# A change to a kernel

A Trainium2 kernel in Tile. Each change is traced through the code before it is run; then its result is given, and at the end why.

## The reference

~~~python
import jax, jax.numpy as jnp
from jax import lax
import numpy as np
D_MODEL = 2048
BATCH = 1
SEQ = 512
DEPTH = 1
DEC_BATCH = 1
DEC_SEQ = 256
PAST_LEN = 128
MIX_WIDTH = D_MODEL
F_WIDTH = MIX_WIDTH // 2
F_GROUPS = 8
F_CH = F_WIDTH // F_GROUPS
A_WIDTH = MIX_WIDTH - F_WIDTH
HEAD_DIM = 64
N_Q_HEADS = A_WIDTH // HEAD_DIM
N_KV_HEADS = 4
GQA_GROUP = N_Q_HEADS // N_KV_HEADS
KV_WIDTH = N_KV_HEADS * HEAD_DIM
IN_WIDTH = F_WIDTH + A_WIDTH + 2 * KV_WIDTH
WINDOW = 128
BLOCK = 128
ROPE_THETA = 10000.0
D_FF = 4 * D_MODEL
EPS = 1e-6
NEG_INF = -1e30
kernel_name = "hymba_fnet_swa_encoder"
def rmsnorm(x, g):
    xf = x.astype(jnp.float32)
    y = xf * lax.rsqrt(jnp.mean(xf * xf, axis=-1, keepdims=True) + EPS)
    return (y * g.astype(jnp.float32)).astype(x.dtype)
def rope_tables(seq_len):
    inv_freq = 1.0 / (ROPE_THETA ** (jnp.arange(0, HEAD_DIM, 2, dtype=jnp.float32) / HEAD_DIM))
    pos = jnp.arange(seq_len, dtype=jnp.float32)
    ang = pos[:, None] * inv_freq[None, :]
    ang = jnp.concatenate([ang, ang], axis=-1)
    return jnp.cos(ang), jnp.sin(ang)
def apply_rope(x, cos, sin):
    half = HEAD_DIM // 2
    x1, x2 = x[..., :half], x[..., half:]
    rot = jnp.concatenate([-x2, x1], axis=-1)
    c = cos[None, :, None, :].astype(x.dtype)
    s = sin[None, :, None, :].astype(x.dtype)
    return x * c + rot * s
def fourier_mix(zf, w_f):
    spec = jnp.fft.fft2(zf.astype(jnp.float32), axes=(1, 3), norm='ortho')
    re = spec.real.astype(zf.dtype)
    return jnp.einsum('bsgc,gcd->bsgd', re, w_f)
def window_attention(q, k, v, sink):
    B, S = q.shape[0], q.shape[1]
    nb = S // BLOCK
    qb = q.reshape(B, nb, BLOCK, N_KV_HEADS, GQA_GROUP, HEAD_DIM)
    pad = ((0, 0), (BLOCK, BLOCK), (0, 0), (0, 0))
    kp = jnp.pad(k, pad).reshape(B, nb + 2, BLOCK, N_KV_HEADS, HEAD_DIM)
    vp = jnp.pad(v, pad).reshape(B, nb + 2, BLOCK, N_KV_HEADS, HEAD_DIM)
    kb = jnp.concatenate([kp[:, :-2], kp[:, 1:-1], kp[:, 2:]], axis=2)
    vb = jnp.concatenate([vp[:, :-2], vp[:, 1:-1], vp[:, 2:]], axis=2)
    scale = HEAD_DIM ** -0.5
    s = jnp.einsum('bnqhgd,bnkhd->bnhgqk', qb, kb).astype(jnp.float32) * scale
    blk = jnp.arange(nb)[:, None] * BLOCK
    qpos = blk + jnp.arange(BLOCK)[None, :]
    kpos = blk - BLOCK + jnp.arange(3 * BLOCK)[None, :]
    valid = (jnp.abs(qpos[:, :, None] - kpos[:, None, :]) <= WINDOW) \
        & (kpos >= 0)[:, None, :] & (kpos < S)[:, None, :]
    s = jnp.where(valid[None, :, None, None, :, :], s, NEG_INF)
    sink_l = sink.astype(jnp.float32).reshape(N_KV_HEADS, GQA_GROUP)[None, None, :, :, None, None]
    m = jnp.maximum(jnp.max(s, axis=-1, keepdims=True), sink_l)
    p = jnp.exp(s - m)
    p = p / (jnp.sum(p, axis=-1, keepdims=True) + jnp.exp(sink_l - m))
    o = jnp.einsum('bnhgqk,bnkhd->bnqhgd', p.astype(v.dtype), vb)
    return o.reshape(B, S, N_Q_HEADS, HEAD_DIM)
def hybrid_layer(x, ln_mix_g, w_in, w_fourier, attn_sink, out_norm_fourier_g,
                 out_norm_attn_g, w_out, ln_mlp_g, w_up, w_down):
    B, S, _ = x.shape
    h = rmsnorm(x, ln_mix_g)
    z = h @ w_in
    o1 = F_WIDTH
    o2 = o1 + A_WIDTH
    o3 = o2 + KV_WIDTH
    zf = z[..., :o1].reshape(B, S, F_GROUPS, F_CH)
    q = z[..., o1:o2].reshape(B, S, N_Q_HEADS, HEAD_DIM)
    k = z[..., o2:o3].reshape(B, S, N_KV_HEADS, HEAD_DIM)
    v = z[..., o3:].reshape(B, S, N_KV_HEADS, HEAD_DIM)
    of = fourier_mix(zf, w_fourier).reshape(B, S, F_WIDTH)
    cos, sin = rope_tables(S)
    q = apply_rope(q, cos, sin)
    k = apply_rope(k, cos, sin)
    oa = window_attention(q, k, v, attn_sink).reshape(B, S, A_WIDTH)
    mixed = jnp.concatenate([rmsnorm(of, out_norm_fourier_g), rmsnorm(oa, out_norm_attn_g)], axis=-1)
    x = x + mixed @ w_out
    h = rmsnorm(x, ln_mlp_g)
    u = jax.nn.relu(h @ w_up)
    x = x + (u * u) @ w_down
    return x
def setup_inputs(seed: int = 0) -> dict:
    key = jax.random.key(seed)
    ks = jax.random.split(key, 16)
    f32 = jnp.float32
    nrm = lambda k, shape, s: jax.random.normal(k, shape, f32) * s
    return {
        'x_prompt': nrm(ks[0], (BATCH, SEQ, D_MODEL), 1.0),
        'x_sample': nrm(ks[1], (DEC_BATCH, DEC_SEQ, D_MODEL), 1.0),
        'ln_mix_g': 1.0 + nrm(ks[2], (DEPTH, D_MODEL), 0.02),
        'w_in': nrm(ks[3], (DEPTH, D_MODEL, IN_WIDTH), D_MODEL ** -0.5),
        'w_fourier': nrm(ks[4], (DEPTH, F_GROUPS, F_CH, F_CH), F_CH ** -0.5),
        'attn_sink': nrm(ks[5], (DEPTH, N_Q_HEADS), 0.5),
        'out_norm_fourier_g': 1.0 + nrm(ks[6], (DEPTH, F_WIDTH), 0.02),
        'out_norm_attn_g': 1.0 + nrm(ks[7], (DEPTH, A_WIDTH), 0.02),
        'w_out': nrm(ks[8], (DEPTH, MIX_WIDTH, D_MODEL), MIX_WIDTH ** -0.5),
        'ln_mlp_g': 1.0 + nrm(ks[9], (DEPTH, D_MODEL), 0.02),
        'w_up': nrm(ks[10], (DEPTH, D_MODEL, D_FF), D_MODEL ** -0.5),
        'w_down': nrm(ks[11], (DEPTH, D_FF, D_MODEL), D_FF ** -0.5),
        'ln_final_g': 1.0 + nrm(ks[12], (D_MODEL,), 0.02),
    }
def trunk(x, ln_mix_g, w_in, w_fourier, attn_sink, out_norm_fourier_g,
          out_norm_attn_g, w_out, ln_mlp_g, w_up, w_down, ln_final_g):
    for l in range(DEPTH):
        x = hybrid_layer(x, ln_mix_g[l], w_in[l], w_fourier[l], attn_sink[l],
                         out_norm_fourier_g[l], out_norm_attn_g[l], w_out[l],
                         ln_mlp_g[l], w_up[l], w_down[l])
    return rmsnorm(x, ln_final_g)
def reference(x_prompt, x_sample, ln_mix_g, w_in, w_fourier, attn_sink,
              out_norm_fourier_g, out_norm_attn_g, w_out, ln_mlp_g, w_up,
              w_down, ln_final_g):
    y_prompt = trunk(x_prompt, ln_mix_g, w_in, w_fourier, attn_sink, out_norm_fourier_g,
                     out_norm_attn_g, w_out, ln_mlp_g, w_up, w_down, ln_final_g)
    y_sample = trunk(x_sample, ln_mix_g, w_in, w_fourier, attn_sink, out_norm_fourier_g,
                     out_norm_attn_g, w_out, ln_mlp_g, w_up, w_down, ln_final_g)
    return (y_prompt, y_sample)
_drawn_inputs = setup_inputs
def setup_inputs(seed=0):
    import zlib
    import numpy as np
    out = dict(_drawn_inputs(seed))
    spreads = {}
    factors = {'attn_sink': 8.0,
     'out_norm_fourier_g': 5.141,
     'out_norm_attn_g': 5.351,
     'ln_mlp_g': 3.671,
     'ln_final_g': 2.914}
    for name, (base, spread) in spreads.items():
        noise = np.random.default_rng([zlib.crc32(name.encode()), seed]).standard_normal(out[name].shape)
        drawn = base * np.exp(spread * noise) if base else spread * noise
        out[name] = __import__('jax').numpy.asarray(drawn.astype(out[name].dtype))
    for name, factor in factors.items():
        out[name] = (out[name] * factor).astype(out[name].dtype)
    return out
~~~

## The kernel

This version passes the check below. Parts that the changes do not touch are left out, as marked.

~~~python
import heapq
import math
from contextlib import ExitStack
import numpy as np
import concourse.bass as bass
import concourse.tile as tile
from concourse import mybir
from concourse._compat import with_exitstack
F32 = mybir.dt.float32
F32R = mybir.dt.float32r
BF16 = mybir.dt.bfloat16
AF = mybir.ActivationFunctionType
ALU = mybir.AluOpType
AX = mybir.AxisListType
PSUM = bass.MemoryType.PSUM
DRAM = bass.MemoryType.DRAM
P = 128
D = 2048
SEQ = 512
DSEQ = 256
T = SEQ + DSEQ
NM = T // P
# ... lines 23 to 27 left out
NKV = 4
# ... lines 29 to 31 left out
HALF = T // 2
NEG = -1e30
@with_exitstack
def hybrid_encoder(ctx: ExitStack, tc: tile.TileContext, a: dict):
# ... lines 36 to 40 left out
    wpool = ctx.enter_context(tc.tile_pool(name="wpool", bufs=1))
# ... lines 42 to 49 left out
    def stat(name, w=NM):
        return cpool.tile([P, w], F32, tag=name, name=name)
    def split(hi, lo, src, scale=None):
        if scale is None:
            nc.scalar.activation(hi, src, AF.Copy)
            nc.vector.tensor_tensor(out=lo, in0=src, in1=f32(hi), op=ALU.subtract)
        else:
            nc.scalar.activation(hi, src, AF.Copy, scale=scale)
            nc.vector.scalar_tensor_tensor(
                out=lo, in0=src, scalar=scale, in1=f32(hi), op0=ALU.mult, op1=ALU.subtract
# ... lines 60 to 64 left out
    def wsplit(raw, g=None):
        hi = wpool.tile(raw.shape, F32R, tag="wh", name="wh", bufs=4)
        lo = wpool.tile(raw.shape, F32R, tag="wl", name="wl", bufs=4)
        if g is None:
            split(hi[:], lo[:], raw[:])
        else:
            for i in range(raw.shape[1]):
                split(hi[:, i, :], lo[:, i, :], raw[:, i, :], g(i))
        return hi, lo
# ... lines 74 to 88 left out
    zf_d = [dpool.tile([P, T], F32, tag=f"zf{i}", name=f"zf{i}") for i in range(FG)]
    zs_d = [dpool.tile([2 * P, T], F32, tag=f"zs{i}", name=f"zs{i}") for i in range(2)]
    kr_d = dpool.tile([4 * P, T], F32, tag="k", name="k")
    qr_d = [[dpool.tile([2 * P, T], F32, tag=f"q{c}{i}", name=f"q{c}{i}") for c in "hl"] for i in range(NKV)]
    of_d = dpool.tile([FG * P, T], F32, tag="of", name="ofd")
    oa_d = [dpool.tile([NH * HD, P], F32, tag=f"oa{i}", name=f"oad{i}") for i in range(NM)]
    y1_d = [[dpool.tile([P, 512], F32, tag=f"y1_{m}_{n}", name=f"y1_{m}_{n}") for n in range(4)] for m in range(NM)]
    x1_d = [[dpool.tile([P, 512], F32, tag=f"x1_{m}_{n}", name=f"x1_{m}_{n}") for n in range(4)] for m in range(NM)]
    w1_d = {x: [[dpool.tile([P, 4, 256], F32, tag=f"{x}{g}{e}", name=f"{x}{g}{e}") for e in range(2)] for g in range(2)] for x in ("s1", "s2")}
    b11_d = [dpool.tile([P, 8, HALF], F32, tag=f"b11{o}", name=f"b11{o}") for o in "hl"]
    s_d = [[dpool.tile([P, 2, HALF], F32, tag=f"s{i}_{j}", name=f"sd{i}_{j}") for j in range(NFF // 4)] for i in range(7)]
# ... lines 100 to 102 left out
    ssx, ssy = stat("ssx", NM * 4), stat("ssy", NM * 4)
# ... lines 104 to 106 left out
    def scale_rows(tmp_pool, ps, g, bufs=None):
# ... lines 108 to 111 left out
    def transpose_scale_split(ps, tmp_pool, src, g, hi, lo, bufs=None):
        transpose4(ps, src)
        split(hi, lo, scale_rows(tmp_pool, ps, g, bufs)[:])
# ... lines 115 to 148 left out
    vhl = vp.tile([P, NM, NKV, 2, HD], F32R, tag="vhl", name="vhl")
    edge(vp)
    kctx = ExitStack()
    with ExitStack() as ph:
        hp = ph.enter_context(tc.tile_pool(name="hp", bufs=1, reuse_waits="tile"))
        pp = ph.enter_context(tc.tile_pool(name="pp1", bufs=4, space=PSUM))
        xr = [[hp.tile([P, 8, HALF], F32, tag=f"xr{k}{t}", name=f"xr{k}{t}") for t in range(2)] for k in range(2)]
        xs = [hp.tile([P, 2, 8, HALF], F32R, tag=f"xs{i}", name=f"xs{i}") for i in range(2)]
        rb = hp.tile([P, T], F32, tag="rb", name="rb")
# ... lines 158 to 163 left out
        def load7(n):
# ... lines 165 to 168 left out
            for i, x in enumerate(terms7.get(s, (s,))[:2]):
# ... lines 170 to 203 left out
        def product7(n):
# ... lines 205 to 208 left out
            if e == 0 and opens:
                for r in range(2):
                    ps7[bank, g, r] = pp.tile([P, 512], F32, **(dict(tag="f", bufs=4) if bank == "Y" and 2 * g + r < 4 else dict(tag="ps", bufs=4)), name="p7")
# ... lines 212 to 242 left out
        def xsum(out, x, y, e):
            nc.vector.tensor_tensor(out=part(out, e), in0=part(x, e), in1=part(y, e), op=ALU.subtract)
        def xhigh(hi, x, e):
            nc.scalar.activation(part(hi, e), part(x, e), AF.Copy)
        def xlow(lo, x, hi, e):
            nc.vector.tensor_tensor(out=part(lo, e), in0=part(x, e), in1=f32(part(hi, e)), op=ALU.subtract)
        (b11, b12), (b21, b22) = [[x[:] for x in row] for row in xr]
# ... lines 250 to 253 left out
        def difference(e):
            fx["d"] = hq["p"].tile([P, 4, HALF], F32, tag="d7", name="d7")[:]
            xsum(fx["d"], b22, b12, e)
# ... lines 257 to 265 left out
        def step(at, n, fn):
            at.setdefault(n, []).append(fn)
        for e in range(2):
            step(high_at, e, lambda e=e: xhigh(h1, b11, e))
            step(low_at, e, lambda e=e: xlow(l1, b11, h1, e))
            step(low_at, 2 + e, lambda e=e: xsum(b11, b22, b11, e))
            step(high_at, 4 + e, lambda e=e: xhigh(h0, b11, e))
            step(low_at, 4 + e, lambda e=e: xlow(l0, b11, h0, e))
# ... lines 274 to 276 left out
            step(low_at, 11 + e, lambda e=e: xsum(b11, b21, b11, e))
            step(high_at, 12 + e, lambda e=e: xhigh(h0, b11, e))
            step(low_at, 13 + e, lambda e=e: xlow(l0, b11, h0, e))
# ... lines 280 to 283 left out
            step(high_at, 18 + e, lambda e=e: xhigh(fx["h12"], b12, e))
            step(low_at, 18 + e, lambda e=e: xlow(fx["l12"], b12, fx["h12"], e))
            step(high_at, 20 + e, lambda e=e: xhigh(h0, b21, e))
            step(low_at, 20 + e, lambda e=e: xlow(l0, b21, h0, e))
        step(low_at, 22, first_block)
        hq = {}
        with tc.tile_pool(name="xp", bufs=2, reuse_waits="tile") as xp:
            wv = [xp.tile([P, 4, 256], F32, tag="raw", name="raw", bufs=4) for _ in range(4)]
            places = xs[1][:].rearrange("p o k t -> p (o k t)").rearrange("p (r o i t) -> p r o i t", r=6, o=2, i=4)
            places = [places[:, i] for i in range(6)]
            places += [xp.tile([P, 2, 4, P], F32R, tag="vt", name="vt", bufs=2)[:] for _ in range(2)]
            xhl = {}
            def load_x(m):
                xt = xp.tile([P, D], F32, tag="xt", name=f"xt{m}", bufs=3)
                if m < 2:
                    for q in range(4):
                        qs = slice(q * 512, (q + 1) * 512)
                        nc.sync.dma_start(xt[:, qs], x_rows(m)[:, qs])
                else:
                    nc.sync.dma_start(xt[:], x_rows(m))
                return xt
            def row_norm(m, xt):
                nc.scalar.activation(xt[:], xt[:], AF.Square, accum_out=ss0[:, m : m + 1])
                rsqrt_of(r0[:, m : m + 1], ss0[:, m : m + 1], D, 1, nc.gpsimd)
            def v_proj(m, between=None):
                pv = pp.tile([P, 512], F32, tag="f", bufs=4, name="pv")
                high = [(0, 0, j) for j in range(4)]
                low = [(1, 0, j) for j in range(4)], [(0, 1, j) for j in range(4)]
                if between is not None:
                    seq = [x for pair in zip(high, low[0]) for x in pair] + low[1]
# ... lines 314 to 321 stand in the diff
                            start=(n == 0 and i == 0), stop=(n == 11 and i == 3),
                        )
                pg = pv[:, :256].rearrange("p (g d) -> p g d", g=NKV)
                return lambda: split(vhl[:, m, :, 0, :], vhl[:, m, :, 1, :], pg, r0[:, m : m + 1])
            def row_scale(m):
                dg = xp.tile([P, P], F32, tag="dg", name="dg", bufs=1)
                nc.gpsimd.tensor_scalar(
                    out=dg[:], in0=ident[:], scalar1=r0[:, m : m + 1], scalar2=1.0, op0=ALU.mult, op1=ALU.mult
                )
                pb = pp.tile([P, 512], F32, tag="f", bufs=4, name="pb")
                nc.tensor.matmul(pb[:, :P], ones[:], dg[:], start=True, stop=True)
                nc.scalar.copy(rb[:, m * P : (m + 1) * P], pb[:, :P])
            def load_wv(j):
                nc.sync.dma_start(wv[j][:], w_in[:, 4 * j : 4 * j + 4, IN_W - 256 :])
            gt = xp.tile([2 * 32, P], F32, tag="gt", name="gt", bufs=1)
            def load_gains(r, *names, queue=nc.sync):
                for x in names:
                    n = a[x].shape[0] // P
                    queue.dma_start(gt[r : r + n, :], a[x].rearrange("(k p) -> k p", p=P))
                    r += n
            def gains(r, n, c0):
                pg = pp.tile([P, 512], F32, tag="f", bufs=4, name="pg")
                nc.tensor.transpose(pg[:, :n], gt[r : r + n, :], ident[r : r + n, r : r + n])
                nc.vector.tensor_scalar(out=gall[:, c0 : c0 + n], in0=pg[:, :n], scalar1=1.0, scalar2=None, op0=ALU.mult)
            with tc.manual_schedule(engines={mybir.EngineType.SP}):
                nc.scalar.dma_start(ident[:], a["c_ident"])
                load_gains(0, "ln_mix_g", queue=nc.scalar)
                xts = [load_x(0)]
                for j in range(4):
# ... lines 351 to 359 stand in the diff
                return pts
            def evacuate(m, pts, js, between=lambda: None):
                t, mm = divmod(m, 3)
                ts = slice(mm * P, (mm + 1) * P)
                made = xhl.setdefault(m, {})
                for j in js:
                    k, e = divmod(j, 2)
                    ks = slice(4 * e, 4 * e + 4)
                    raw = xr[k][t][:, ks, ts]
                    gb = g0[:, 4 * j : 4 * j + 4].rearrange("p (k o) -> p k o", o=1).to_broadcast([P, 4, P])
                    nc.vector.tensor_tensor(out=raw, in0=pts[j][:].rearrange("p (k t) -> p k t", k=4), in1=gb, op=ALU.mult)
                    if (k, t) == (0, 0):
                        made[j] = (xs[0][:, 0, ks, ts], xs[0][:, 1, ks, ts], raw)
                    else:
                        pl = places.pop(0)
                        places.append(pl)
                        made[j] = (pl[:, 0], pl[:, 1], raw)
                between()
                for j in js:
                    hi, lo, raw = made[j]
                    nc.scalar.activation(hi, raw, AF.Copy)
                for j in js:
                    hi, lo, raw = made[j]
                    nc.vector.tensor_tensor(out=lo, in0=raw, in1=f32(hi), op=ALU.subtract)
            def split_wv(j):
                wv[j] = wsplit(wv[j])
            def idle(n):
                pw = pp.tile([P, 512], F32, tag="f", bufs=4, name="pw")
                for i in range(n):
                    nc.tensor.matmul(pw[:, :P], ones[:], ones[:], start=True, stop=True)
            idle(7)
            with tc.manual_schedule(engines={mybir.EngineType.SP, mybir.EngineType.Activation, mybir.EngineType.DVE}):
                pts = four(0)
                idle(6)
                evacuate(0, pts, range(4))
                for j in range(4):
# ... lines 396 to 402 stand in the diff
                    if m == 1:
                        gains(32, 2 * NK, NK)
                    if m > 0:
                        row_scale(m - 1)
                    if m + 1 < NM:
                        evacuate(m + 1, pts, (0, 1))
                        evacuate(m + 1, pts, (2, 3))
                    v_split()
                    if m + 1 < NM:
                        row_norm(m + 1, xts[m + 1])
                    if m + 3 < NM:
                        xts.append(load_x(m + 3))
                    if m == 3:
                        load7(0)
# ... lines 417 to 428 stand in the diff
                row_scale(NM - 1)
        with tc.tile_pool(name="hq", bufs=1, reuse_waits="tile") as hq["p"], tc.manual_schedule(
            engines={mybir.EngineType.SP, mybir.EngineType.Activation, mybir.EngineType.DVE}
        ):
            for n in range(2, 5):
                load7(n)
            high7(2)
            for n in range(NP7):
                for fn in high_at.get(n, ()):
                    fn()
                sum7(n + 3)
                high7(n + 3)
                low7(n + 2)
                for fn in low_at.get(n, ()):
                    fn()
                product7(n)
                out7(n - 1)
                load7(n + 5)
            out7(NP7 - 1)
            out7(-1)
        whole = [[(fx["h11"], fx["l11"]), (fx["h12"], fx["l12"])], [(h0, l0), (h1, l1)]]
        fctx = ExitStack()
        fp = fctx.enter_context(tc.tile_pool(name="fp", bufs=1, reuse_waits="tile"))
        cc = fp.tile([P, 2, P], F32, tag="cc", name="cc")
        ssf = fp.tile([P, T], F32, tag="ssf", name="ssf")
        fst = {}
        def load_group(g):
            wf = fp.tile([P, P], F32, tag="wf", name="wf", bufs=2)
            nc.sync.dma_start(wf[:], a["w_fourier"][g])
            z = fp.tile([P, T], F32, tag="zf", name="zf", bufs=2)
# ... lines 459 to 468 left out
        def fold(g):
            z, wf = fst.pop(g)
            nc.vector.tensor_tensor(out=z[:], in0=z[:], in1=rb[:], op=ALU.mult)
            pc = pp.tile([P, 512], F32, tag="f", bufs=4, name="pc")
# ... lines 473 to 500 left out
        def stage1(g, b):
            sh, sl, cw, ah, al = fst[g]
            pa = pp.tile([P, 512], F32, tag="f", bufs=4, name="pa")
# ... lines 504 to 528 left out
        def stage2(g):
            ah, al = fst.pop(g)[3:]
            pe = pp.tile([P, 512], F32, tag="f", bufs=4, name="pe")
            pz = pp.tile([P, 512], F32, tag="f", bufs=4, name="pz2")
# ... lines 533 to 536 left out
            of = fp.tile([P, T], F32, tag="of", name="of")
# ... lines 538 to 540 left out
            nc.vector.tensor_scalar(out=of[:, 512:768], in0=pz[:, 0:256], scalar1=math.sqrt(2.0), scalar2=None, op0=ALU.mult)
            if g == 0:
                nc.gpsimd.tensor_tensor(out=ssf[:], in0=of[:], in1=of[:], op=ALU.mult)
            else:
                sq = fp.tile([P, T], F32, tag="zf", name="sq", bufs=2)
                nc.gpsimd.tensor_tensor(out=sq[:], in0=of[:], in1=of[:], op=ALU.mult)
                nc.gpsimd.tensor_tensor(out=ssf[:], in0=ssf[:], in1=sq[:], op=ALU.add)
            nc.scalar.activation(of[:], of[:], AF.Copy, scale=gcat[:, g : g + 1])
            nc.scalar.dma_start(of_d[g * P : (g + 1) * P, :], of[:])
        def fourier_norm():
            ps_r = pp.tile([P, 512], F32, tag="f", bufs=4, name="ps_r")
            for m in range(NM):
                nc.tensor.matmul(ps_r[:, m : m + 1], ssf[:, m * P : (m + 1) * P], ones[:, 0:1], start=True, stop=True)
            rsqrt_of(r1[:], ps_r[:, :NM], FG * P, NM)
            fctx.close()
            zo["p"] = ph.enter_context(tc.tile_pool(name="zo", bufs=1, reuse_waits="tile"))
        zo = {}
        kt = {}
        def open_attention():
            kp = kt["kp"] = kctx.enter_context(tc.tile_pool(name="kp", bufs=1, side="right", reuse_waits="tile"))
            for name, shape, src in (
                ("mask", [P, 384], a["c_mask"]), ("cosr", [P, T], a["c_cos"]), ("sinr", [P, T], a["c_sin"]),
                ("sink", [P, 64], a["attn_sink"].partition_broadcast(P)),
            ):
                kt[name] = kp.tile(shape, F32, tag=name, name=name)
                nc.sync.dma_start(kt[name][:, : src.shape[1]], src)
            for t in (kt["cosr"][:], kt["sinr"][:]):
                nc.vector.tensor_tensor(out=t, in0=t, in1=rb[:], op=ALU.mult)
            kt["kd"] = kp.tile([P, NKV, T], F32R, tag="kd", name="kd")
# ... lines 570 to 576 stand in the diff
        ys = {}
        def cross(pair, s):
            ts = slice(s * 256, (s + 1) * 256)
            y = ys[pair, s] = kt["kp"].tile([P, 2, 256], F32, tag="zy", name="zy", bufs=2)
            for b in range(2):
                nc.gpsimd.tensor_tensor(out=y[:, b], in0=zt[pair][:, 1 - b, ts], in1=kt["sinr"][:, ts], op=ALU.mult)
        def turned(pair, s):
            ts = slice(s * 256, (s + 1) * 256)
            z, y = zt[pair][:, :, ts], ys.pop((pair, s))
            cb = kt["cosr"][:, ts].rearrange("p (o t) -> p o t", o=1).to_broadcast([P, 2, 256])
            nc.vector.tensor_tensor(out=z, in0=z, in1=cb, op=ALU.mult)
            for b, op in enumerate((ALU.subtract, ALU.add)):
                nc.vector.tensor_tensor(out=z[:, b], in0=z[:, b], in1=y[:, b], op=op)
        def parts(pair, s, when=lambda dt, fn: fn()):
            ts = slice(s * 256, (s + 1) * 256)
            z = zt[pair][:, :, ts]
            out, scale = ([kr_d[o * 2 * P : (o + 1) * 2 * P] for o in range(2)], None) if pair == 0 else (qr_d[order[pair]], HD ** -0.5)
# ... lines 594 to 600 stand in the diff
                low = lambda: nc.vector.tensor_tensor(out=z.bitcast(F32R), in0=z, in1=f32(hi[:]), op=ALU.subtract)
            else:
                nc.scalar.activation(hi[:], z, AF.Copy, scale=scale)
                low = lambda: nc.vector.scalar_tensor_tensor(
                    out=z.bitcast(F32R), in0=z, scalar=scale, in1=f32(hi[:]), op0=ALU.mult, op1=ALU.subtract
                )
            put(0, f32(hi[:]))
            when(t_zl, low)
            when(t_zp, lambda: put(1, z))
        def load_k():
            nc.sync.dma_start(f32(kt["kd"][:]), kr_d[:].rearrange("(p h) t -> p h t", h=NKV))
        units = [(b, g) for b in range(NM) for g in range(NKV)]
        state = {}
# ... lines 614 to 620 stand in the diff
                    nc.sync.dma_start(f32(qs[i * HD : (i + 1) * HD, o]), qr_d[g][o][:, t0].rearrange("(d h) t -> d h t", h=4))
        todo = {}
        def after(piece, fn):
            todo.setdefault(piece, []).append(fn)
        for g in range(FG):
            p0 = (0.5, 1.5, 2.5, 3.5, 4.5, 5.5, 6.5, 7.5)[g]
            if g > 0:
                after(p0 - 1, lambda g=g: load_group(g))
            after(p0, lambda g=g: fold(g))
            for b in range(3):
                after(p0 + 1 + (b == 2) * 0.5, lambda g=g, b=b: stage1(g, b))
            after(p0 + 2, lambda g=g: stage2(g))
        after(10, fourier_norm)
# ... lines 634 to 647 stand in the diff
        in_raw, in_w = {}, {}
        def piece_load(p):
            if p < n_in:
                j, c0 = p % 4, cols[p // 4]
                in_raw[p] = wload(w_in[:, 4 * j : 4 * j + 4, c0 : c0 + 256], 4, 256)
            elif p < n_in + 2:
                out_load(p - n_in)
        def piece_split(p):
            if p < n_in:
                raw = in_raw.pop(p)
                wh, wl = in_w[p] = [wpool.tile([P, 4, 256], F32R, tag=f"w{c}", name=f"w{c}", bufs=4) for c in "hl"]
                hi, lo = (w[:].rearrange("p i (d h) -> p i h d", h=4) for w in (wh, wl))
                split(hi, lo, raw[:].rearrange("p i (h d) -> p i h d", h=4))
                piece_load(p + 2)
            else:
                out_split(p - n_in, p - n_in < 2)
        with tc.manual_schedule(engines={mybir.EngineType.SP}):
            piece_load(0)
            piece_load(1)
        piece_split(0)
        piece_split(1)
        last = ExitStack()
        for piece in range(n_in):
            pair, j = divmod(piece, 4)
            if piece == 19:
                last.enter_context(tc.manual_schedule(engines={mybir.EngineType.SP, mybir.EngineType.Activation, mybir.EngineType.DVE, mybir.EngineType.Pool}))
            if j == 0:
                ps = [[pp.tile([P, 512], F32, tag="ps", bufs=4, name="pz") for _ in range(2)] for _ in range(2)]
            piece_split(piece + 2)
            wh, wl = in_w.pop(piece)
            for c in range(2):
                cs = slice(c * P, (c + 1) * P)
# ... lines 680 to 687 left out
                if j == 3:
                    if c == 0 and pair >= 2:
                        z_tile(pair)
                    if pair < 2:
                        zs = fp.tile([P, T], F32, tag="zs", name="zs", bufs=2)
                        put = [zs[:, :HALF], zs[:, HALF:]]
                    else:
                        put = [zt[pair][:, c, s * HALF : (s + 1) * HALF] for s in range(2)]
                    for s in range(2):
                        (nc.vector.tensor_copy if piece == n_in - 1 and c == 1 else nc.scalar.copy)(put[s], ps[c][s][:, :HALF])
                    if pair < 2:
                        nc.scalar.dma_start(zs_d[pair][c * P : (c + 1) * P, :], zs[:])
# ... lines 700 to 711 left out
    pp3 = att.enter_context(tc.tile_pool(name="pp3", bufs=1, space=PSUM, reuse_waits="tile"))
    mask, sink, kd = (kt[c] for c in ("mask", "sink", "kd"))
    def key_blocks(b):
        lo, hi = (0, 3) if b < 4 else (4, 5)
        return max(lo, b - 1), min(hi, b + 1)
    def qk(u, heads):
        b, g = units[u]
# ... lines 719 to 721 left out
        for h in heads:
            s = tiles.pop("s", None) or pp3.tile([P, 512], F32, tag="s", name="s", bufs=3)
            st[f"s{h}"] = s
            for o in range(2):
                nc.tensor.matmul(s[:, :nk], st["qs"][:, 1 - o, h, :], kd[:, g, k0 * P : k0 * P + nk], start=(o == 0), stop=(o == 1))
    def row_max(u, heads):
        b, g = units[u]
# ... lines 729 to 743 left out
        hs = slice(heads[0], heads[-1] + 1)
# ... lines 745 to 747 left out
    def exps(u, heads):
        b, g = units[u]
# ... lines 750 to 759 left out
    def normalize(u):
        k0, k1 = key_blocks(units[u][0])
# ... lines 762 to 770 left out
        st["pt"] = {}
    def trans(u, kb):
        st = state[u]
        k0, k1 = key_blocks(units[u][0])
        if k0 + kb > k1:
            return
        pt = tiles.pop("t", None) or pp3.tile([P, 512], F32, tag="t", name="t", bufs=3)
        for h in range(4):
            nc.tensor.transpose(pt[:, h * P : (h + 1) * P], st["p"][:, h, kb * P : (kb + 1) * P], ident[:])
        th = ap_.tile([P, 512], F32R, tag="th", name="th", bufs=4)
        tl = ap_.tile([P, 512], F32R, tag="tl", name="tl", bufs=4)
        later(t_th, lambda: nc.scalar.activation(th[:], pt[:], AF.Copy))
        later(t_tl, lambda: nc.vector.tensor_tensor(out=tl[:], in0=pt[:], in1=f32(th[:]), op=ALU.subtract))
        st["pt"][kb] = (th, tl)
    def pv(u, kb):
        b, g = units[u]
# ... lines 787 to 793 left out
        th, tl = st["pt"].pop(kb)
# ... lines 795 to 820 left out
    def load_oa(m, when=lambda dt, fn: fn(), spare=None):
        oa_tiles(m)
        oh, ol, sr = oa[m]
        if spare is None:
            raws = [op.tile([P, 4, P], F32, tag="oar", name="oar", bufs=2)[:] for _ in range(2)]
# ... lines 826 to 833 left out
                nc.scalar.activation(raw, raw, AF.Square)
            nc.vector.tensor_tensor(out=raws[1], in0=raws[1], in1=raws[0], op=ALU.add)
        def reduce():
            nc.vector.tensor_reduce(out=sr[:], in_=raws[1].rearrange("p k t -> p t k"), op=ALU.add, axis=AX.X)
        when(t_oa0, lambda: parts_of(0))
        when(t_oa1, lambda: parts_of(1))
        when(max(t_sq, t_oa0, t_oa1), squares)
        when(max(t_red, t_sq, t_oa0, t_oa1), reduce)
    pace, t_first, t_qk, d_qk, t_max, t_exp, t_norm = 7.37, 4, -4.5, 1.73, 0.4, 2.65, 3.65
    t_trans, d_trans, t_th, t_tl, t_pv, d_pv, t_ob, t_os, t_put = 9.2, 1.05, 1.2, 1.4, 16.2, 0, 0.5, -0.6, 2.2
    t_w, t_of, t_xc, t_y, t_oa, t_oa0, t_oa1, t_lq = 42.05, 7.45, -0.05, 2.7, 67, 4.2, 4.95, 1.5
    t_low = {2: 3.3}
    t_cross, t_turn, t_parts = (0, 0.1, 52), (3, 6, 56), (8.7, 9.8, 58.2)
    t_sq, t_red, t_w3, d_w, t_of1, t_of2, t_lof, t_la = 6.7, 7.9, 1.65, 2.15, 3, 6.5, 15.2, 1
    events, clock = [], [0.0, 0]
    def at(t, fn):
        clock[1] += 1
        heapq.heappush(events, (t, clock[1], fn))
    def later(dt, fn):
        at(clock[0] + dt, fn)
    def run_events(t):
        while events and events[0][0] <= t:
            clock[0], _, fn = heapq.heappop(events)
            fn()
    for u in range(len(units)):
        t = pace * u + t_first
        for h in range(4):
            dt = t_qk + d_qk * h
            at(t + dt, lambda u=u, h=h: qk(u, (h,)))
# ... lines 863 to 870 stand in the diff
    for s in range(3):
        at(t_cross[s], lambda s=s: cross(len(cols) - 1, s))
        at(t_turn[s], lambda s=s: turned(len(cols) - 1, s))
        at(t_parts[s], lambda s=s: parts(len(cols) - 1, s, later))
    at(t_oa, lambda: load_oa(0, later))
    for m in range(1, NM - 1):
        at(8 * (18 + m) - t_la, lambda m=m: load_oa(m, later))
    def split_of(m):
        for i, raw in enumerate(of_raw[m]):
            w = raw.shape[1]
            hi, lo = (ofs[m][o][:, w * i : w * i + w, :] for o in range(2))
            nc.scalar.activation(hi, raw[:], AF.Copy)
            low = lambda hi=hi, lo=lo, raw=raw: nc.vector.tensor_tensor(out=lo, in0=raw[:], in1=f32(hi), op=ALU.subtract)
            if m in t_low:
                later(t_low[m], low)
            else:
                low()
        if m == 3:
            load_of(5)
    def proj_slot(outs, pieces, step=lambda k: None, late=0):
        for k in range(8):
            wh, wl = pieces[k // 2]
            for ps, lh, ll in outs:
                for n, (l, w) in enumerate(((lh, wh), (lh, wl), (ll, wh))):
                    if n == 2 and k < late:
                        continue
                    nc.tensor.matmul(ps, l(k), w[:, k % 2, :], start=(k == 0 and n == 0), stop=(k == 7 and n == 2))
                for kk in range(late if k == late - 1 else 0):
                    nc.tensor.matmul(ps, ll(kk), pieces[kk // 2][0][:, kk % 2, :], start=False, stop=False)
            step(k)
    load_of(1)
    ofs = [[op.tile([P, FG, P], F32R, tag=f"of{c}{m}", name=f"of{c}{m}") for c in "hl"] for m in range(NM)]
    at(-2, lambda: split_of(0))
    at(t_w3, lambda: out_split(3, False))
    for i, t in ((4, 20), (5, 22), (6, 28), (7, 36)):
        at(t, lambda i=i: out_load(i))
    for m in range(2, 5):
        at(8 * m - t_lof, lambda m=m: load_of(m))
    for m in range(1, NM):
        at(8 * m - {1: t_of1, 2: t_of2}.get(m, t_of), lambda m=m: split_of(m))
    for n in range(4):
        for j in range(4):
            at(48 * n + t_w + d_w * j, lambda i=4 * n + 4 + j: out_split(i))
    if True:
        tiles = {"s": pp3.tile([P, 512], F32, tag="s", name="s", bufs=3), "mm": pp3.tile([P, 512], F32, tag="mm", name="pm", bufs=2), "t": pp3.tile([P, 512], F32, tag="t", name="t", bufs=3)}
        run_events(-0.5)
        for n in range(4):
            for m in range(NM):
                ps = tiles.pop("mm", None) or pp3.tile([P, 512], F32, tag="mm", name="pm", bufs=2)
                slot = n * NM + m
# ... lines 921 to 940 left out
    def x1_transpose(pt, n, mp, yp):
        for s in range(2):
            transpose4(pt[:, s, :], yp[:, s, :])
    def x1_factors(pt, n, mp, when=lambda dt, fn: fn()):
        cx = bp.tile([P, 8, 2, P], F32, tag="cx", name="cx", bufs=2)
        gb = gm[:, 4 * n : 4 * n + 4].rearrange("p (i r o) -> p r i o", i=2, o=1).to_broadcast([P, 2, 2, P])
        for s in range(2):
            nc.vector.tensor_tensor(
                out=cx[:, 2 * s : 2 * s + 2], in0=pt[:, s, :].rearrange("p (i r t) -> p r i t", i=2, r=2), in1=gb, op=ALU.mult
            )
        k0, ts = 2 * (n % 2), slice(mp * P, (mp + 1) * P)
# ... lines 952 to 958 left out
        for i, (f, c, w) in enumerate(((0, 0, 2), (2, 3, 5))):
            hi, lo = (xf[:, f : f + w, o, k0 : k0 + 2, ts] for o in range(2))
            when(u_hi * i, lambda hi=hi, c=c, w=w: nc.scalar.activation(hi, cx[:, c : c + w], AF.Copy))
            when(
                u_hi * i + u_lo, lambda hi=hi, lo=lo, c=c, w=w: nc.vector.tensor_tensor(
                    out=lo, in0=cx[:, c : c + w], in1=f32(hi), op=ALU.subtract
                )
            )
    NG = DFF // 512
# ... lines 968 to 970 left out
    p_d = [[dpool.tile([P, 2, HALF], F32, tag=f"p{q}_{g}", name=f"pd{q}_{g}") for g in range(NG)] for q in range(4)]
    units = [(0, g) for g in range(NG)] + [(1, g) for g in (NG - 1, *range(NG - 1))]
    uw, uo, ux, ups = {}, {}, {}, {}
    C11, C12, C22, C21 = range(4)
    def up_load(u, name):
        if u >= len(units):
            return
        kh, g = units[u]
        c, par = int(name[1]) - 1, int(name[2]) - 1
        pool, tag, bufs = (wpool, "raw", 2) if c == 0 else (up, "ur", 4)
# ... lines 981 to 1009 left out
    def up_product(u, s):
        kh, g = units[u]
        _, f, bank = steps[s]
        if s == first_of[bank]:
            ups[u, bank] = pp.tile([P, 2, 512], F32, tag="ps", name="pu")
        ps = ups[u, bank]
# ... lines 1016 to 1025 left out
    right = [[xf[:, f] for _, f, _ in steps], []]
    def up_tile(u, q, load=False):
        o = uo[u, q] = up.tile([P, 2, HALF], F32, tag="o", name="o", bufs=8)
        if load:
            nc.gpsimd.dma_start(o[:], p_d[q][units[u][1]][:])
# ... lines 1031 to 1038 left out
    def up_put(u, q):
        nc.scalar.dma_start(p_d[q][units[u][1]][:], uo.pop((u, q))[:])
    def up_relu2(u, q, dst):
# ... lines 1042 to 1044 left out
        if dst:
            nc.scalar.dma_start(dst[units[u][1]][:], o)
    def up_left(u, i, x, y, op):
        sm = uo[u, {6: C22, 4: C11}[i]] if u == len(units) - 1 and i in (4, 6) else up.tile([P, 2, HALF], F32, tag="sm", name="sm", bufs=3)
        nc.vector.tensor_tensor(out=sm[:], in0=uo[u, x][:], in1=uo[u, y][:], op=op)
        (nc.gpsimd if u == len(units) - 1 else nc.scalar).dma_start(s_d[i][units[u][1]][:], sm[:])
    def up_out(u, s):
        if units[u][0] == 0:
# ... lines 1053 to 1059 left out
        if s in (1, 4, 5, 6):
            up_relu2(u, q, {C11: s_d[2], C22: s_d[3], C12: a21_d}.get(q))
    def up_after(u, s):
        if u < 0 or units[u][0] == 0:
# ... lines 1064 to 1073 left out
    def up_step(u, s):
        q = 7 * u + s
        at = lambda d: divmod(q + d, 7)
        more = lambda d: q + d < 7 * len(units)
        if more(2):
            up_low(*at(2))
        up_product(u, s)
        if more(3):
            up_sum(*at(3))
            up_high(*at(3))
        if q > 0:
            up_out(*at(-1))
# ... lines 1086 to 1089 left out
        for x in {0: ("a21", "a22"), 1: ("a11",), 3: ("a12",)}.get(s, ()):
            up_load(u + 1, x)
        v = u if s == 0 else u + 1
        if NG < v < len(units) and s in (0, 4, 5, 6):
            up_tile(v, {4: C11, 5: C12, 6: C22, 0: C21}[s], True)
        i, o = divmod(q - 7 * (NG - 3) - 2, 2)
        if i in (0, 1):
            if (i, o) == (0, 0):
                right.append(up_ctx.enter_context(tc.tile_pool(name="xs", bufs=2, side="right", reuse_waits="tile")))
# ... lines 1099 to 1112 left out
    def x2_sums(i):
        ta, tb = (up.tile([P, 2, HALF], F32, tag="o", name="xt", bufs=8) for _ in range(2))
# ... lines 1115 to 1121 left out
    def x2_split(i):
        fs, src = xq[i].pop(0)
        hi, lo = (up.tile([P, 2, HALF], F32R, tag="sm", name="xhl", bufs=3) for _ in range(2))
        split(hi[:, : len(fs)], lo[:, : len(fs)], src)
        for j, f in enumerate(fs):
            for o, x in enumerate((hi, lo)):
# ... lines 1128 to 1136 left out
    with tc.tile_pool(name="pp4", bufs=1, space=PSUM, reuse_waits="tile") as pq, tc.manual_schedule(
        engines={mybir.EngineType.Activation, mybir.EngineType.DVE, mybir.EngineType.Pool, mybir.EngineType.SP}
    ):
        yps = {}
        def turn_loads(half):
# ... lines 1142 to 1159 left out
            at(max(8 * half + u_xr, clock[0]), add)
# ... lines 1161 to 1166 left out
        def x1_rows(n, mp, yp, outs):
            t = 24 * n + 8 * mp + 8
            rows = list(zip((mp, mp + 3), outs))
# ... lines 1170 to 1178 left out
            def factors():
                pt = pq.tile([P, 2, 512], F32, tag="pt", name="ptx", bufs=1)
                x1_transpose(pt, n, mp, yp)
                later(u_cx, lambda: x1_factors(pt, n, mp, later))
            at(t + u_sum, sums)
            at(t + u_sum + u_sq, squares)
            if (n, mp) == (3, 2):
                pending.append((n, mp, yp))
            else:
                at(t + u_tr, factors)
# ... lines 1189 to 1194 left out
        for half in range(2, 12):
            at(8 * (half - 1) + u_ld, lambda half=half: turn_loads(half))
        for n in range(3):
            for j in range(4):
                at(24 * n + u_w + u_dw * j, lambda i=4 * n + 20 + j: out_split(i))
        for x in ("a11", "a12"):
            at(75, lambda x=x: up_load(0, x))
        for s in range(2):
            at(90.2 + 2.2 * s, lambda s=s: (up_high(0, s), up_low(0, s)))
        for n in range(4):
            pieces = out_w[1, n]
            for mp in range(3):
# ... lines 1207 to 1209 left out
                if n == 0:
                    at(8 * half + u_r, lambda mp=mp: row_factors(mp))
# ... lines 1212 to 1216 left out
    pp = ctx.enter_context(tc.tile_pool(name="pp5", bufs=4, space=PSUM, reuse_waits="tile"))
    manual = ctx.enter_context(tc.manual_schedule(engines={mybir.EngineType.Activation, mybir.EngineType.DVE}))
    pts = [(pp.tile([P, 2, 512], F32, tag="ps", name="ptx"), n, mp) for n, mp, _ in pending]
    up_product(0, 0)
    up_product(0, 1)
    for (pt, n, mp), (_, _, yp) in zip(pts, pending):
        x1_transpose(pt, n, mp, yp)
    out_ctx.close()
    up_ctx = ExitStack()
    up = up_ctx.enter_context(tc.tile_pool(name="up", bufs=1, reuse_waits="tile"))
# ... lines 1227 to 1284 left out
    def last_rows(u, ps):
        r = NM - 1
# ... lines 1287 to 1294 left out
        pq = pp.tile([P, 2, 512], F32, tag="ps", name="pdq")
# ... lines 1296 to 1312 left out
        for c in range(2):
            x, cs = (x0, x1)[c], slice(512 - 512 * c, 1024 - 512 * c)
# ... lines 1315 to 1349 left out
    def loads(u):
        kh, i, j = dunits[u]
        g = kh * HP // 2 + j
        srcs = [x[g] for x in left_terms.get(i, (s_d[i],))]
        ss = [factor_tile(u, what) for what, _ in zip(("sr", "s2"), srcs)]
# ... lines 1355 to 1357 left out
    def sums(u):
# ... lines 1359 to 1363 left out
        for t, o in ws:
            if o is not None:
# ... lines 1366 to 1379 left out
    def products(u, ps, m, cols=(0, 512), out=None, j0=0, j1=NFF // 8 - 1):
        _, i, j = dunits[u]
        (sh, sl, _), whl = parts[u]
        for c0 in cols:
            o = ps[m][:, c0 : c0 + 512] if out is None else out
            ts, ns = slice(m * P, (m + 1) * P), slice(c0, c0 + o.shape[1])
            for q, t in ((0, 0), (0, 1), (1, 0), (1, 1), (0, 2), (1, 2)) if u == 1 and m == 0 else ((0, 0), (0, 1), (0, 2), (1, 0), (1, 1), (1, 2)):
                wh, wl, _ = whl[q]
# ... lines 1388 to 1400 left out
    UL = len(units) - 1
    for u in range(len(units)):
        for s in range(2 if u == 0 else 0, 7):
            up_step(u, s)
            x2_jobs.get((u, s), lambda: None)()
            if u == 0 and s == 3:
                for x in pts:
# ... lines 1408 to 1415 left out
    ps = [pp.tile([P, 2, 512], F32, tag="ps", name="pd") for _ in range(3)]
    ps = [x[:].rearrange("p a b -> p (a b)") for x in ps]
# ... lines 1418 to 1430 left out
    acc = [[None, None] for m in range(NM)]
    for i in range(2 * NM):
        if i == 2 * NM - 1:
# ... lines 1434 to 1442 left out
    for u, (kh, i, j) in enumerate(dunits):
        if j == 0 and u > 0:
            ps = [pp.tile([P, 2, 512], F32, tag="ps", name="pd") for _ in range(3)]
# ... lines 1446 to 1450 left out
        if 1 <= u <= NM:
            for n in range(4):
                nc.gpsimd.dma_start(acc4(u - 1, n), x1_d[u - 1][n][:])
        if u == NM + 1:
# ... lines 1455 to 1459 left out
        def evacuate(m, ns=None, i=i, ps=ps):
            for r, c, sign in results[i]:
                x, y = acc[3 * r + m][c][:], ps[m]
                if ns is not None:
# ... lines 1464 to 1474 left out
        if final and j == HP // 2 - 2:
            take(ps[2][:, 512:], NM - 1, 1536)
# ... lines 1477 to 1496 left out
        if behind is not None:
# ... lines 1498 to 1555 left out
~~~

## The check

Each version is built for the chip and then run in the instruction-level simulator with its race detector on. The run must end, and the outputs must be finite and agree with the reference within bounds. A version can fail by a data race, a semaphore race, a deadlock, NaN or inf, wrong values, a read of memory that it has not written, or a refusal by the build. The simulator fills memory that was never written with NaN and refuses most reads of bytes that still belong to an earlier tile. Tile gives a tile its slot at its first write; tiles of one tag take their slots in the order in which the code first writes them, while other ready work may be reordered; a deadlock over slots is found when the kernel is built.

## Change 1, to the kernel above

~~~diff
--- before.py
+++ after.py
@@ -314,8 +314,8 @@
                 else:
                     seq = [x for three in zip(high, low[1], low[0]) for x in three]
                 for n, (l, r, j) in enumerate(seq):
-                    if n == 10 and between is not None:
-                        between()
+                    if between is not None and n in between:
+                        between[n]()
                     for i in range(4):
                         nc.tensor.matmul(
                             pv[:, :256], xhl[m][j][l][:, i], wv[j][r][:, i, :],
@@ -351,9 +351,9 @@
                     load_wv(j)
                 xts.append(load_x(1))
                 load_gains(32, "ln_mlp_g", "out_norm_fourier_g", "out_norm_attn_g")
-            def four(m):
-                pts = [pp.tile([P, 512], F32, tag="ps", bufs=4, name="pt") for _ in range(4)]
-                for j in range(4):
+            def four(m, js=range(4), pts=()):
+                pts = list(pts) + [pp.tile([P, 512], F32, tag="ps", bufs=4, name="pt") for _ in js]
+                for j in js:
                     transpose4(pts[j], xts[m][:, j * 512 : (j + 1) * 512])
                     if m == 0 and j == 0:
                         gains(0, NK, 0)
@@ -396,7 +396,10 @@
                     split_wv(j)
                 row_norm(0, xts[0])
                 xts.append(load_x(2))
-                v_split = v_proj(0, lambda: pts.__setitem__(slice(None), four(1)))
+                v_split = v_proj(0, {
+                    8: lambda: pts.__setitem__(slice(None), four(1, (0, 1))),
+                    10: lambda: pts.__setitem__(slice(None), four(1, (2, 3), pts)),
+                })
                 for m in range(NM):
                     if m > 0 and m + 1 < NM:
                         pts = four(m + 1)
@@ -417,12 +420,10 @@
                         load7(1)
                         for o in range(2):
                             nc.scalar.dma_start(b11_d[o][:], f32(xs[0][:, o]))
-                    if m == NM - 1:
-                        xsum(b11, b12, b11, 0)
-                        xsum(b11, b12, b11, 1)
                     if m > 0:
                         v_split = v_proj(m)
                 for n in range(2):
+                    xsum(b11, b12, b11, n)
                     high7(n)
                     low7(n)
                 v_split()
@@ -570,7 +571,7 @@
         zt = {}
         t_zl, t_zp = 1.1, 1.9
         def z_tile(pair):
-            zt[pair] = zo["p"].tile([P, 2, T], F32, tag="zs", name="zs") if pair in (2, 3) else kt["kp"].tile([P, 2, T], F32, tag="zs", name="zs", bufs=2)
+            zt[pair] = zo["p"].tile([P, 2, T], F32, tag="zs", name="zs") if pair in (2, 3) else kt["kp"].tile([P, 2, T], F32, tag="zs", name="zs")
         def load_z(pair):
             z_tile(pair)
             nc.sync.dma_start(zt[pair][:], zs_d[pair][:].rearrange("(b p) t -> p b t", p=P))
@@ -594,7 +595,7 @@
             if pair == len(cols) - 1:
                 hi = kt["kp"].tile([P, 2, 256], F32R, tag="zy", name="zh", bufs=2)
             else:
-                hi = kt["kp"].tile([P, 2, 4, P], F32R, tag="qs", name="zh", bufs=2)[:, 0].rearrange("p (b h) t -> p b (h t)", b=2)
+                hi = kt["kp"].tile([P, 2, 4, P], F32R, tag="qs", name="zh", bufs=3)[:, 0].rearrange("p (b h) t -> p b (h t)", b=2)
             put = lambda o, x: nc.scalar.dma_start(out[o][:, ts].rearrange("(b p) t -> p b t", p=P), x)
             if scale is None:
                 nc.scalar.activation(hi[:], z, AF.Copy)
@@ -614,7 +615,7 @@
         def load_q(u):
             b, g = units[u]
             t0 = slice(b * P, (b + 1) * P)
-            qs = kt["kp"].tile([P, 2, 4, P], F32R, tag="qs", name="qs", bufs=2)
+            qs = kt["kp"].tile([P, 2, 4, P], F32R, tag="qs", name="qs", bufs=3)
             state[u] = {"qs": qs}
             for i in range(2):
                 for o in range(2):
@@ -634,14 +635,14 @@
         after(10, open_attention)
         cols = [2048, 1536, 1024, 1280, 1792]
         order = [None, 2, 0, 1, 3]
-        for pair, t, ahead in ((0, 10.5, 10), (2, 11.5, None), (1, 13.5, 11), (3, 15, None)):
+        for pair, t, ahead in ((0, 10.5, 10), (2, 11.5, None), (3, 15, None), (1, 16.5, 12)):
             if ahead is not None:
                 after(ahead, lambda pair=pair: load_z(pair))
             for s in range(3):
                 after(t + s // 2 * 0.5, lambda pair=pair, s=s: cross(pair, s))
                 after(t + 0.5 + s // 2 * 0.5, lambda pair=pair, s=s: (turned(pair, s), parts(pair, s)))
         after(15, load_k)
-        for u in range(2):
+        for u in range(3):
             after(17.5 + 0.5 * u, lambda u=u: load_q(u))
         after(18, lambda: load_of(0, [kt["kp"].tile([P, 4, P], F32, tag="zy", name="ofr", bufs=2) for _ in range(2)]))
         n_in = 4 * len(cols)
@@ -863,8 +864,8 @@
             at(t + dt + t_max, lambda u=u, h=h: row_max(u, (h,)))
             at(t + dt + t_exp, lambda u=u, h=h: exps(u, (h,)))
         at(t + t_norm, lambda u=u: normalize(u))
-        if u + 2 < len(units):
-            at(t + t_lq + 2 * (u == 1), lambda u=u: load_q(u + 2))
+        if u + 3 < len(units):
+            at(t + t_lq + 2 * (u == 1), lambda u=u: load_q(u + 3))
         for kb in range(3):
             at(t + t_trans + d_trans * kb, lambda u=u, kb=kb: trans(u, kb))
             at(t + t_pv + d_pv * kb, lambda u=u, kb=kb: pv(u, kb))
~~~

### Trace

1. Hunks in order.
- `v_proj`: a dict `between` replaces the single call at n == 10.
- `four`: takes `js` and earlier `pts`; PSUM tag "ps", bufs=4.
- First `v_proj` call: tiles 0,1 of m=1 at n=8, tiles 2,3 at n=10.
- `xsum(b11, b12, b11, e)` moves from the m == NM-1 trip into the loop before `high7(n)`.
- `z_tile`: kp tag "zs" drops `bufs=2`, so the pool's `bufs=1` holds.
- kp tag "qs": 2 to 3 bufs, in `parts` and in `load_q`.
- Rotation order becomes 0, 2, 3, 1, with pair 1 at 16.5 and its load at 12; three early `load_q` calls.
- Attention events: `load_q(u + 3)` in place of `load_q(u + 2)`.

2. `v_proj(0, {...})`. With `between` given, `seq` is four pairs (n 0 to 7) followed by low[1] (n 8 to 11). At n=8, `four(1, (0, 1))` makes two "ps" tiles and `pts` becomes length 2. At n=10, `list(pts)` plus two gives length 4, and `pts[2]`, `pts[3]` are the new ones, so indices agree. Do the slots come free? The four tiles of m=0 are read by the DVE multiplies of `evacuate(0, pts, range(4))`, which the code issues earlier, and those need only the transposes already on the PE. No cycle arises. For m=1, `if m == 0 and j == 0` does not fire. The accumulation group in `pv` is on its own "f" tile, and the transposes go to other banks, so an interleaved `first_mm` clears nothing of it.

3. `if between is not None and n in between` with `between=None` short-circuits for m > 0. The name is safe.

4. The moved `xsum`. It writes part e of b11 = `xr[0][0]` from b12 = `xr[0][1]`. Block b12 belongs to t=1, m=3..5, whose last `evacuate(5, ...)` is issued in the trip m=4. The new place is later, so all b12 writes precede it. The readers of raw b11 that matter are the hi/lo splits of m=0..2, also earlier. Does `high7(0)` need part 1 of the sum? `xsum` for e=0 stands before `high7(0)` and e=1 before `high7(1)`; the body of `high7` is left out. The later `step` entries pair e with n in the same way (`step(high_at, e, ... xhigh(h1, b11, e))`), which read b11 after both sums. Nothing printed contradicts the split.

5. kp "zs" at one slot. Tiles in order: pair 0 (load at 10), pair 1 (load at 12), pair 4 (`z_tile(pair)` at piece 19, j == 3). Pair 0 is used at 10.5 (cross 0, 1), 11 (turned/parts 0, 1, then cross 2) and 11.5 (turned/parts 2). The load at 12 follows all of these. Pair 1 ends at 17.5, ahead of piece 19's copies. Each new first write comes after the old tile's last access in the code, so the wait points backwards.

6. zo "zs" is one slot for pairs 2 and 3. Pair 2 ends at 12.5; pair 3 is first written at piece 15. Its cross at 15 keeps the old time. That slot use is unaltered.

7. "zy" at two slots. Pair 3 runs at 15, 15.5, 16; pair 1 at 16.5, 17, 17.5. At t+0.5 the list is turned 0, turned 1, cross 2, so two y tiles are live at most. `load_of(0, ...)` at 18 comes after.

8. Space. A "zs" tile is 2·768·4 = 6144 bytes per partition, one removed; a "qs" tile is 2·4·128·4 = 4096, one added. kp shrinks by 2048 bytes.

9. Who writes what `load_q` reads? `order = [None, 2, 0, 1, 3]`: pair 1 writes `qr_d[2]`, pair 2 writes `qr_d[0]`, pair 3 writes `qr_d[1]`, pair 4 writes `qr_d[3]`. `units` runs g fastest, so unit u < 4 has b=0 and g=u.
- `load_q(0)` at 17.5: `qr_d[0]`, written at 12. Good.
- `load_q(1)` at 18: `qr_d[1]`, written at 15.5. Good.
- `load_q(2)` at 18.5: `qr_d[2]` block 0, written by `parts(1, 0)` at 17. Good.

10. The next one is unit 3, now loaded by u=0 of the event loop. `t = pace * u + t_first` = 4, and `t + t_lq + 2 * (u == 1)` = 4 + 1.5 + 0 = 5.5. So `load_q(3)` runs at 5.5 and reads `qr_d[3][o][:, 0:128]` for o = 0, 1.

11. When is `qr_d[3]` written? Only by `parts(len(cols) - 1, s, later)`, at `t_parts = (8.7, 9.8, 58.2)`. Part s=0 covers columns 0 to 255; its `put(0, ...)` is issued at 8.7 and `put(1, z)` at 8.7 + 1.9 = 10.6. The heap pops by time, so the read at 5.5 is traced before both writes. Before the change, unit 3 was loaded by u=1 at 7.37 + 4 + 1.5 + 2 = 14.87, after 10.6: the term `2 * (u == 1)` delayed exactly that load. With u + 3 the delay falls on unit 4 (g=0), which does not need it.

12. Can another writer fill those bytes first? In `parts`, `out` is `qr_d[order[pair]]`, and only pair 4 maps to 3; the pieces before call `parts` for pairs 0 to 3 only. `dpool` gives each `qr_d` tile its own tag. Can dependency tracking rescue it? Tile tracks dependencies from access history: the read at 5.5 has no earlier write, and the later puts become writes after a read. The DMA therefore fetches never-written DRAM into the new "qs" tile, whose slot (unit 0's) is released by qk at 4 - 4.5 + 1.73·3 = 4.69 at the latest.

13. Remaining trips. `load_q(4)` at 14.87 reads `qr_d[0]`. `load_q(7)` (u=4, about 34.98) reads `qr_d[3]` block 1, written by 9.8 + 1.9 at the latest. Units 19 and 23 (b=4, 5) need columns from 512, written by 58.2 + 1.9 at the latest; `load_q(19)` comes at u=16, 117.9 + 5.5. Those are sound. Only unit 3 is early.

14. Weighing. One fault is certain on every schedule: unit 3's query loads are ordered ahead of the only writes of `qr_d[3]`. The first sign should be the read of unwritten memory itself; if it were let through, NaN would follow in unit 3's scores. The forecast is a failure as a read of memory never written, with NaN the second candidate.

Verdict before the run: it reads memory that it has not written, or goes out of bounds (chance of passing: 3 in 100).

### Result

The version produced NaN or inf.

~~~text
NonfiniteError: qh3_87 has 32768 nan elements, 100%
~~~

## Trying a fix

Steps 10 to 12 found it: qh3 is the high half `qr_d[3][0]`, and the 32768 NaN elements are its 256 rows by unit 3's 128 columns, read at 5.5 before the put at 8.7. The delay must move from u == 1 to u == 0.

~~~diff
--- before.py
+++ after.py
@@ -866,5 +866,5 @@
         at(t + t_norm, lambda u=u: normalize(u))
         if u + 3 < len(units):
-            at(t + t_lq + 2 * (u == 1), lambda u=u: load_q(u + 3))
+            at(t + t_lq + 7 * (u == 0), lambda u=u: load_q(u + 3))
         for kb in range(3):
             at(t + t_trans + d_trans * kb, lambda u=u, kb=kb: trans(u, kb))
~~~

Unit 3 is now loaded at 12.5, after the puts of parts 0 and 1, the last at 11.7, and before its first use at 21.61. Unit 4 is loaded at 12.87, after unit 1's last qk at 12.06, so the slot order stays 3, 4. No space is added. The remaining risk is a fault that the NaN hid, chiefly in the moved `xsum`, where the body of `high7` is left out. Chance of passing: 90 in 100.

The patched version passed the check.

The run confirms that the load at 12.5 closes the fault, and that the NaN hid no second one which the check can see; the patched version was not run on a chip. The patch cures the fault: both writes of unit 3's columns now precede the read. The try's sentence that the delay must move from u == 1 to u == 0 is not enough as it stands: the old delay of 2 at u == 0 would load unit 3 at 7.5, still before the put at 8.7. The cure rests on the new size of the delay, 7. It gives up part of unit 3's longer lead and unit 4's extra delay of 2, and keeps the rest of the change. The doubt about `xsum` was a guess at the left-out `high7`, and no run tested that hunk alone.

## Why change 1 failed

The rule comes from the code: the events run in time order, and a read traced before its first write has no earlier write for Tile to order it after. The later puts count only as writes after a read. In the passing kernel u = 1 loaded unit 3 at 11.37 + 1.5 + 2 = 14.87. Without the extra 2 that load would have come at 12.87, still after the put at 10.6, so what broke the order was the move of the load from u = 1 to u = 0. A chip would be harmed too: the same program order makes unit 3 use whatever stale bytes the DRAM buffer holds (not run).

The trace in hindsight. The forecast had the real cause. Steps 10 to 12 decided it, and they hold. Step 14 said "The first sign should be the read of unwritten memory itself"; the check instead reported NaN, which the trace had placed second. Step 4 rests on the left-out body of `high7`. The patched version keeps the moved `xsum`, the single "zs" slot, the third "qs" slot and the new rotation order, so those doubts are settled as far as the check goes.

To carry over. When a prefetch distance grows, recompute for each early unit when its load is issued and when the writes of its source are issued. A delay keyed to a loop index then falls on another unit, and its size must be worked out again from those times.
